# A change to a kernel

A Trainium2 kernel in raw Bass. Each change is traced through the code before it is run; then its result is given, and at the end why.

## The inputs

From the reference program:

~~~python
D_MODEL = 1024
BATCH = 1
SEQ = 128
DEPTH = 2
DEC_BATCH = 1
DEC_SEQ = 2048
PAST_LEN = 128
GRID_W = 64
D_MIX = D_MODEL
BRANCH_W = D_MIX // 4
Q_BLOCK = 128
ROPE_THETA = 10000.0
EPS = 1e-6
MLA_V = 64
MLA_HEADS = BRANCH_W // MLA_V
MLA_NOPE = 64
MLA_ROPE = 32
MLA_QK = MLA_NOPE + MLA_ROPE
MLA_Q_RANK = 192
MLA_KV_RANK = 128
MLA_W = MLA_HEADS * MLA_V
SSD_P = 64
SSD_HEADS = BRANCH_W // SSD_P
SSD_W = SSD_HEADS * SSD_P
SSD_GROUPS = 2
SSD_N = 64
SSD_CONV = 3
SSD_CHUNK = 128
SSD_CONV_CH = SSD_W + 2 * SSD_GROUPS * SSD_N
CF_W = BRANCH_W
CF_K = 31
GQA_HD = 64
GQA_HEADS = BRANCH_W // GQA_HD
GQA_KV_HEADS = 2
GQA_W = GQA_HEADS * GQA_HD
SPLITS = (MLA_Q_RANK, MLA_KV_RANK, MLA_ROPE, MLA_W,
          SSD_CONV_CH, 2 * SSD_HEADS, SSD_W,
          CF_W, CF_W, CF_W,
          GQA_W, GQA_KV_HEADS * GQA_HD, GQA_KV_HEADS * GQA_HD, GQA_W)
IN_W = sum(SPLITS)
kernel_name = 'hybrid_diffusion_mla_ssd_conformer_gqa'
~~~

The reference program's inputs, by name, type and shape:

~~~text
x_prompt: float32 [1, 128, 1024]
x_sample: float32 [1, 2048, 1024]
cache_mla_ckv: float32 [1, 2, 128, 128]
cache_mla_krope: float32 [1, 2, 128, 32]
cache_gqa_k: float32 [1, 2, 128, 2, 64]
cache_gqa_v: float32 [1, 2, 128, 2, 64]
state_ssd: float32 [1, 2, 2, 4, 64, 64]
c: float32 [1, 1024]
c_ctx: float32 [1024]
w_mod: float32 [2, 1024, 3072]
b_mod: float32 [2, 3072]
norm_g: float32 [2, 1024]
w_in: float32 [2, 1024, 2920]
w_out: float32 [2, 1024, 1024]
mla_q_norm_g: float32 [2, 192]
mla_w_uq: float32 [2, 192, 384]
mla_kv_norm_g: float32 [2, 128]
mla_w_ukv: float32 [2, 128, 512]
mla_q_head_g: float32 [2, 96]
mla_k_head_g: float32 [2, 96]
ssd_conv_w: float32 [2, 3, 512]
ssd_conv_b: float32 [2, 512]
ssd_dt_bias: float32 [2, 2, 4]
ssd_a_log: float32 [2, 2, 4]
ssd_d: float32 [2, 4]
ssd_norm_g: float32 [2, 256]
cf_conv_w: float32 [2, 31, 256]
cf_conv_b: float32 [2, 256]
cf_ln_g: float32 [2, 256]
cf_ln_b: float32 [2, 256]
gqa_q_g: float32 [2, 64]
gqa_k_g: float32 [2, 64]
~~~

## The kernel

This version passes the check below. Parts that the changes do not touch are left out, as marked.

~~~python
from contextlib import ExitStack
import numpy as np
import concourse.bass as bass
from concourse import mybir
F32 = mybir.dt.float32
F32R = mybir.dt.float32r
I32 = mybir.dt.int32
ALU = mybir.AluOpType
ACT = mybir.ActivationFunctionType
AX = mybir.AxisListType
P = 128
D = 1024
# ... lines 13 to 16 left out
NT = NLAT + 1
CTX = NT - 1
NSLOT = NT + 1
EPS = 1e-6
# ... lines 21 to 28 left out
QR, KVR, ROPE, NOPE, QK, HD = 192, 128, 32, 64, 96, 64
NH = 8
# ... lines 31 to 44 left out
    ctx = np.concatenate([np.ones((P, ROPE)), np.zeros((P, ROPE)), np.ones((P, HD)), np.zeros((P, HD))], 1)
    return np.concatenate([lat, ctx], 0).astype(np.float32)
RT = 2 * ROPE + 2 * HD
START = 1
class Chain:
    def __init__(self, eng, sem, per=0, n=0):
        self.eng, self.sem, self.base, self.per, self.k = eng, sem, n * per if per else 0, per, 0
    def __call__(self, ins):
        self.k += 1
        ins.then_inc(self.sem, 1)
        self.eng.wait_ge(self.sem, self.base + self.k + START)
    def go(self, ins):
        self.k += 1
        ins.then_inc(self.sem, 1)
    def settle(self):
        self.eng.wait_ge(self.sem, self.base + self.k + START)
    def tile(self, n):
        assert self.k in (0, self.per), (self.sem, self.k)
        self.base, self.k = n * self.per, 0
    def end(self):
        assert self.k in (0, self.per), (self.sem, self.k)
# ... lines 66 to 71 left out
def emit(ins, sem, eng, value):
    ins.then_inc(sem, 1)
    eng.wait_ge(sem, value + START)
def rsqrt_steps(dve, step, y, v, t):
    step(dve.tensor_scalar(y.bitcast(I32), v.bitcast(I32), -0.5, 1597463007.0, ALU.mult, ALU.add))
    for _ in range(3):
        step(dve.scalar_tensor_tensor(t, y, -0.5, y, ALU.mult, ALU.mult))
        step(dve.tensor_tensor(t, t, v, ALU.mult))
        step(dve.scalar_tensor_tensor(y, t, 1.5, y, ALU.add, ALU.mult))
# ... lines 81 to 83 left out
class Scope:
    def __init__(self, nc, x, tag):
        self.nc, self.x, self.tag, self.sems = nc, x, tag, []
    def sb(self, name, shape, dt=F32):
        return self.x.enter_context(self.nc.sbuf_tensor(f"{self.tag}_{name}", shape, dt))
    def ps(self, name, shape):
        return self.x.enter_context(self.nc.psum_tensor(f"{self.tag}_{name}", shape, F32))
    def sem(self, name):
        self.sems.append(self.x.enter_context(self.nc.semaphore(f"{self.tag}_{name}")))
        return self.sems[-1]
    def start(self):
        for sem in self.sems:
            self.nc.gpsimd.sem_clear(sem)
            self.nc.gpsimd.sem_inc(sem, START)
        self.nc.all_engine_barrier()
    def block(self):
        self.start()
        return self.x.enter_context(self.nc.Block())
# ... lines 102 to 105 left out
        block = s.block()
        @block.gpsimd
        def _(pool):
            step = Chain(pool, made)
            step(pool.memset(K.ident[:, :], 0.0))
            step(pool.affine_select(out=K.ident[:, :], in_=K.ident[:, :], compare_op=ALU.not_equal, fill=1.0,
                                    base=0, pattern=[[-1, P]], channel_multiplier=1))
            step(pool.memset(K.ident2[:, :], 0.0))
            for base in (0, -HD):
                step(pool.affine_select(out=K.ident2[:, :], in_=K.ident2[:, :], compare_op=ALU.not_equal,
                                        fill=1.0, base=base, pattern=[[-1, HD]], channel_multiplier=1))
            step(pool.memset(K.ones[:, :], 1.0))
            for m, (cm, pat, base) in enumerate([(1, -1, -1), (-1, 1, -1), (-1, 1, 0), (1, -1, 0)]):
                step(pool.affine_select(out=K.tri[:, m, :], in_=K.ones[:, :], compare_op=ALU.is_ge, fill=0.0,
                                        base=base, pattern=[[pat, P]], channel_multiplier=cm))
def modulation_phase(nc, A, K, S, W):
    RING, NB = 4, 6
# ... lines 123 to 129 left out
        rows = s.sb("rows", [HD + 2, DEPTH, NB // 2, 512])
# ... lines 131 to 134 left out
        pt = s.ps("pt", [P, 2 * DC, 2])
        pg = s.ps("pg", [P, 512])
        small, cond, tanhed, silued, rowed, turned, kept, spread, gated, dch = (
            s.sem(n) for n in ("small", "cond", "tanhed", "silued", "rowed", "turned", "kept", "spread", "gated", "dch"))
        loaded = [s.sem(f"loaded{i}") for i in range(RING)]
        used, zeroed, stored = s.sem("used"), s.sem("zeroed"), s.sem("stored")
        zeros = s.sb("zeros", [QK - HD, NSLOT * P])
        block = s.block()
# ... lines 143 to 174 left out
        def _(pool):
            pool.memset(zeros[:, :], 0.0).then_inc(zeroed, 1)
# ... lines 177 to 201 left out
        def _(act):
            act.wait_ge(cond, 32 + START)
            act.activation(th[:, :, :], cc[:, :, :], ACT.Tanh, scale=0.5).then_inc(tanhed, 1)
            for i in range(4 * DEPTH):
                act.wait_ge(spread, i + 1 + START)
                l, k, h = i // 4, i // 2 % 2, i % 2
                act.activation(gate[:, 2 * l + k, 512 * h:512 * (h + 1)], pg[:, :], ACT.Copy, scale=0.5).then_inc(gated, 1)
# ... lines 209 to 240 left out
GROUP = 2 * P
NGRP = LAT // GROUP
XC_CTX, YC_CTX = LAT + 1, LAT + KW // 2
# ... lines 244 to 247 left out
    at = 0
# ... lines 249 to 255 left out
        self.loaded = [self.s.sem(f"loaded{i}") for i in range(4)]
# ... lines 257 to 270 left out
def channels_phase(nc, A, K, S, l, xin, W):
    hi, lo, hi_next, lo_next = W.hi[0], W.lo[0], W.hi[1], W.lo[1]
    with ExitStack() as x:
# ... lines 274 to 278 left out
        XB = [s.sb(f"XB{i}", [P, 4, 2 + GROUP]) for i in range(2)]
        XY, XH = (W.raw[i][:, :].rearrange("p (f t) -> p f t", f=4) for i in (2, 3))
# ... lines 281 to 285 left out
        bank = [s.ps(f"b{i}", [P, 2, GROUP]) for i in range(6)]
# ... lines 287 to 290 left out
        block = s.block()
# ... lines 292 to 354 left out
        def _(pool):
            pool.memset(XB[0][:, :, 0:2], 0.0).then_inc(q["padded"], 1)
        @block.tensor
        def _(pe):
# ... lines 359 to 373 left out
            for g in range(NGRP + 1):
# ... lines 375 to 378 left out
                for i in range(4):
# ... lines 380 to 382 left out
                    for f in range(2):
                        cols = slice((2 * i + f) * P, (2 * i + f + 1) * P)
                        for c in range(DC):
                            if g == 0 and i == 0 and f == 0:
                                pe.wait_ge(q["w_lo"], c + 1 + START)
                            H, L = hh[g % 2][:, 0:n, c, :], hl[g % 2][:, 0:n, c, :]
# ... lines 389 to 490 left out
                def step(ins):
                    left[0] -= 1
                    if left[0]:
                        rms(ins)
                    else:
                        ins.then_inc(q["r_ready"], 1)
# ... lines 497 to 570 left out
def gates_phase(nc, A, K, S, l, W):
# ... lines 572 to 574 left out
    WIN = ALL // 2 + ALL % 2
    with ExitStack() as x:
# ... lines 577 to 590 left out
        block = s.block()
# ... lines 592 to 621 left out
        def _(pool):
            for n in range(NT):
                if n >= 2:
                    pool.wait_ge(q["done"], 2 * (n - 1) + START)
                pool.dma_start(ht[n % 2][:, :, :, :].rearrange("p s c t -> p s (c t)"), S.HT[n, :, :, :]).then_inc(ht_loaded[n % 2], 16)
        @block.tensor
        def _(pe):
            for n in range(NT):
                pe.wait_ge(ht_loaded[n % 2], 16 * loads(n))
                for h in range(2):
                    k = 2 * n + h
                    if k >= 8:
                        pe.wait_ge(q["gt_ready"], k - 7 + START)
                    cols = slice(h * HB, (h + 1) * HB)
                    for c in range(DC):
                        H, L = ht[n % 2][:, 0, c, :], ht[n % 2][:, 1, c, :]
                        pe.matmul(b[k % 8][:, :], H, hi[:, c, cols], start=(c == 0), stop=False)
                        pe.matmul(b[k % 8][:, :], H, lo[:, c, cols], start=False, stop=False)
                        mm = pe.matmul(b[k % 8][:, :], L, hi[:, c, cols], start=False, stop=(c == DC - 1))
                    mm.then_inc(q["done"], 1)
        @block.scalar
        def _(act):
            for k in range(2 * NT):
                act.wait_ge(q["done"], k + 1 + START)
                if k >= 2:
                    act.wait_ge(q["gt_ready"], k - 1 + START)
                act.activation(TH[k % 2][:, :], b[k % 8][:, :], ACT.Tanh, scale=0.5).then_inc(q["tanh_ready"], 1)
                if k % 2 and 6 <= k < 6 + 2 * DC:
                    c = (k - 6) // 2
                    act.wait_ge(q[f"next_loaded{c % 2}"], 16 * len(HEADS) * (c // 2 + 1) + START)
                    split_high(act, hi_next, W.raw[c % 2], c, wide, q["next_hi"])
# ... lines 653 to 693 left out
def heads_phase(nc, A, K, S, l, W):
    hi, lo = W.hi[0], W.lo[0]
    NE = A_G + NDT
    with ExitStack() as x:
        s = Scope(nc, x, f"head{l}")
        wuq = s.sb("wuq", [QK, 2, 4 * QK])
        wukv = s.sb("wukv", [P, 4 * P])
# ... lines 701 to 709 left out
        ss, v, r, tmp = (s.sb(n, [P, 16]) for n in ("ss", "v", "r", "tmp"))
        krss = [s.sb(f"krss{i}", [P, 1]) for i in range(2)]
        ql = s.sb("ql", [P, QR])
        ck = s.sb("ck", [P, KVR])
        LT = s.sb("LT", [P, 3, P])
        qsq = s.sb("qsq", [P, 4, QK])
        KV = s.sb("KV", [P, 4, P])
# ... lines 717 to 726 left out
        KST = s.sb("KST", [QK, 2, 4, P], F32R)
        GST = s.sb("GST", [P, 3, 2, P], F32R)
# ... lines 729 to 736 left out
        block = s.block()
        @block.sync
        def _(sp):
# ... lines 740 to 751 left out
            for n in range(NT + 2):
                if n < NT:
                    rows = slice(n * P, (n + 1) * P)
# ... lines 755 to 799 left out
        def _(pool):
            for n in range(NT):
                if n >= 2:
                    pool.wait_ge(q["t3_done"], n - 1 + START)
                pool.dma_start(ht[n % 2][:, :, :, :].rearrange("p s c t -> p s (c t)"), S.HT[n, :, :, :]).then_inc(ht_loaded[n % 2], 16)
        @block.tensor
        def _(pe):
            def project(n, out, a, e):
                for c in range(DC):
                    H, L = ht[n % 2][:, 0, c, :], ht[n % 2][:, 1, c, :]
# ... lines 810 to 847 left out
        def _(act):
            def square(out, src, n, total):
                return act.activation(out, src, ACT.Square, scale=float(n) ** -0.5, accum_out=total)
            for n in range(NT + 2):
# ... lines 852 to 861 left out
                if 1 <= n <= NT:
# ... lines 863 to 866 left out
                    act.activation(ksq[:, :, :], bK[:, :].rearrange("p (h d) -> p h d", h=4)[:, :, 0:NOPE], ACT.Square,
                                   scale=float(QK) ** -0.5).then_inc(q["sq_ready"], 1)
# ... lines 869 to 888 left out
        def _(dve):
# ... lines 890 to 917 left out
            def heads(m):
                def rows(a, b_, w_):
                    return r[:, a:b_].unsqueeze(2).broadcast_to([P, b_ - a, w_])
                def gain(ap, i, h):
# ... lines 922 to 946 left out
            def lows(m):
                dve.wait_ge(q["qst_ready"], m + 1 + START)
                dve.tensor_tensor(QST[:, 1, :, :], bQ[0:QK, :].rearrange("p (h t) -> p h t", h=4), QST[:, 0, :, :].bitcast(F32),
                                  ALU.subtract).then_inc(q["qlow_ready"], 1)
                dve.wait_ge(q["kst_ready"], m + 1 + START)
                dve.tensor_tensor(KST[:, 1, :, :], bR[0:QK, :].rearrange("p (h t) -> p h t", h=4), KST[:, 0, :, :].bitcast(F32),
                                  ALU.subtract).then_inc(q["klow_ready"], 1)
                dve.wait_ge(q["gst_ready"], m + 1 + START)
                dve.tensor_tensor(GST[:, :, 1, :], bG[:, 0:3 * P].rearrange("p (k t) -> p k t", k=3), GST[:, :, 0, :].bitcast(F32),
                                  ALU.subtract).then_inc(q["glow_ready"], 1)
            for n in range(NT + 2):
# ... lines 958 to 960 left out
                    latents(n)
                if 1 <= n <= NT:
# ... lines 963 to 1059 stand in the diff
    with ExitStack() as x:
        s = Scope(nc, x, f"scan{l}")
        n8 = [P, NT, 8]
        X = s.sb("X", [P, 4, NT * P + 2])
        XT = s.sb("XT", [P, NT, 3 * P])
        Z = s.sb("Z", [P, NT, W4])
        xd = s.sb("xd", [P, NT, W4])
        SB = s.sb("SB", [P, NLAT, W4])
        SF = [s.sb(f"SF{i}", [P, W4]) for i in range(2)]
        SC = s.sb("SC", [P, 2, W4])
        R = [s.sb(f"R{i}", [P, 2, 4, P]) for i in range(NR)]
        L = [s.sb(f"L{i}", [P, 2, 4, P]) for i in range(2)]
        G = s.sb("G", [P, 2, 2, P])
        xw = [s.sb(f"xw{i}", [P, 4, HD]) for i in range(2)]
        xdt = [s.sb(f"xdt{i}", [P, 2, 4, HD]) for i in range(2)]
        T = s.sb("T", [P, 2, 4, HD])
        y = s.sb("y", [P, W4])
        OB = [s.sb(f"OB{i}", [P, W4]) for i in range(3)]
        fin = s.sb("fin", [P, 4, HD])
        dt, dA = s.sb("dt", n8), s.sb("dA", n8)
        t, u, d, e, g = (s.sb(n, n8) for n in ("t", "u", "d", "e", "g"))
        E = s.sb("E", [P, 6, NT, 4])
# ... lines 1082 to 1087 stand in the diff
        names = ("small skip_loaded zeroed s_loaded z_loaded x_loaded0 x_loaded1 x_loaded2 x_loaded3 t_ready u_ready ln_ready "
# ... lines 1089 to 1096 stand in the diff
        def piece(n):
            at = conv_at(n, 1)
            return next(i for i, (a, b) in enumerate(PIECES) if a <= at < b)
        def h4(ap):
            return ap.rearrange("p (h d) -> p h d", d=HD)
        def per_head(ap, w=HD):
            return ap.unsqueeze(2).broadcast_to([P, ap.shape[-1], w])
        def diagonal(ap, h):
            rows = slice(h // 2 * HD, h // 2 * HD + HD)
            return ap[rows, h * HD:(h + 1) * HD]
        @block.sync
        def _(sp):
            with nc.allow_non_contiguous_dma(reason="narrow rows"):
                sp.dma_start(dt[:, :, :], S.DT.rearrange("(n p) c -> p n c", p=P)).then_inc(q["small"], 16)
                sp.dma_start(bias[:, :], A["ssd_dt_bias"][l].rearrange("d h -> (d h)").partition_broadcast(P)).then_inc(q["small"], 16)
                sp.dma_start(al[:, :], A["ssd_a_log"][l].rearrange("d h -> (d h)").partition_broadcast(P)).then_inc(q["small"], 16)
                a, b = PIECES[0]
                sp.dma_start(X[:, :, a:b], S.XC[:, :, a:b].rearrange("f p t -> p f t")).then_inc(q["x_loaded0"], 16)
                sp.dma_start(dsk[:, :], A["ssd_d"][l].partition_broadcast(P)).then_inc(q["skip_loaded"], 16)
                sp.wait_ge(q["zeroed"], 1 + START)
                for dr in range(2):
                    for grp in range(2):
                        sp.dma_start(si[:, dr, grp, grp * HD:(grp + 1) * HD],
                                     A["state_ssd"][0, l, dr, 2 * grp:2 * grp + 2].rearrange("h p n -> (h p) n")).then_inc(q["s_loaded"], 16)
# ... lines 1121 to 1127 stand in the diff
                if k == 1:
                    sp.wait_ge(q["fin_ready"], 1 + START)
                    for dr in range(2):
                        for grp in range(2):
                            sp.dma_start(A["new_state_ssd"][0, l, dr, 2 * grp:2 * grp + 2].rearrange("h p n -> (h p) n"),
                                         fin[:, 2 * dr + grp, :]).then_inc(q["f_stored"], 16)
# ... lines 1134 to 1139 stand in the diff
            zero(pool.memset(si[:, :, :, :], 0.0))
# ... lines 1141 to 1153 stand in the diff
                n = BACK[i]
                pe.wait_ge(q[f"x_loaded{piece(n)}"], 16 + START)
                if i >= 2:
                    pe.wait_ge(q["xt_ready"], i - 1 + START)
                at = i % 2 * 512
                for f in range(3):
                    mm = pe.transpose(pS[:, at + f * P:at + (f + 1) * P], X[:, f, cols(n)], K.ident[:, :])
                mm.then_inc(q["turned"], 1)
            def made_back(i):
# ... lines 1163 to 1165 left out
                pe.matmul(pM[i % 2][:, 0:W4], XT[:, BACK[i], 2 * P:3 * P], xw[i % 2][:, :, :].rearrange("p h d -> p (h d)"),
                          start=True, stop=True).then_inc(q["bst_done"], 1)
            def scores(k):
# ... lines 1169 to 1172 left out
                for grp in range(2):
                    rows = slice(grp * HD, (grp + 1) * HD)
                    mm = pe.matmul(pG[:, grp * 512:grp * 512 + P], X[rows, 2, cols(FWD[k])], X[rows, 3, cols(FWD[k])], start=True, stop=True)
                mm.then_inc(q["scores_done"], 1)
            def segments(k):
# ... lines 1178 to 1185 left out
                mm.then_inc(q["seg_done"], 1)
            def made(k):
                pe.wait_ge(q["xw_ready"], k + 1 + START)
                if k >= 2:
                    pe.wait_ge(q["s_ready"], k - 1 + START)
                pe.matmul(pM[k % 2][:, 0:W4], XT[:, FWD[k], 2 * P:3 * P], xw[k % 2][:, :, :].rearrange("p h d -> p (h d)"),
                          start=True, stop=True).then_inc(q["st_done"], 1)
            def carried(k):
                n = FWD[k]
                pe.wait_ge(q["s_ready"], k + START)
                pe.wait_ge(q["off_read"], k - 1 + START)
                pe.matmul(pO[:, 0:W4], X[:, 3, cols(n)], SF[k % 2][:, :], start=True, stop=True)
                pe.matmul(pO[:, W4:2 * W4], X[:, 3, cols(n)], SB[:, n, :], start=True, stop=True).then_inc(q["off_done"], 1)
# ... lines 1199 to 1214 stand in the diff
            turn(1)
            pe.wait_ge(q["s_loaded"], 64 + START)
            for i in range(4):
                mm = pe.transpose(pY[:, i * P:(i + 1) * P], si[:, i // 2, i % 2, :], K.ident[:, :])
            mm.then_inc(q["init_turned"], 1)
            pe.wait_ge(q["da_ready"], 1 + START)
            f4, b4 = dA[:, :, 0:4], dA[:, :, 4:8]
            for kind, (tri, steps) in enumerate(((K.tri[:, AFTER, :], f4), (K.tri[:, UPTO, :], f4), (K.tri[:, FROM, :], b4),
                                                 (K.ones[:, :], f4), (K.tri[:, BEFORE, :], b4), (K.ones[:, :], b4))):
                mm = pe.matmul(pO[:, kind * 4 * NT:(kind + 1) * 4 * NT], tri, steps, start=True, stop=True)
            mm.then_inc(q["sums_done"], 1)
            for i in range(NLAT):
# ... lines 1227 to 1235 stand in the diff
            segments(0)
            scores(0)
            pe.wait_ge(q["bs_ready"], NLAT + START)
# ... lines 1239 to 1248 left out
        def _(act):
# ... lines 1250 to 1254 left out
            def copy(i):
                act.wait_ge(q["turned"], i + 1 + START)
                act.activation(XT[:, BACK[i], :], pS[:, i % 2 * 512:i % 2 * 512 + 3 * P], ACT.Copy).then_inc(q["xt_ready"], 1)
            def skip(i):
                act.wait_ge(q["xt_ready"], i + 1 + START)
                for h in range(4):
# ... lines 1261 to 1266 stand in the diff
            act.activation(E[:, :, :, :], pO[:, 0:24 * NT], ACT.Exp).then_inc(q["factors_ready"], 1)
            act.wait_ge(q["skip_loaded"], 16 + START)
            for i in range(NT):
                if i >= 2:
# ... lines 1271 to 1277 stand in the diff
            ins.then_inc(q["fin_ready"], 1)
            for k in range(NT):
                act.wait_ge(q["seg_done"], k + 1 + START)
                if k >= 2:
# ... lines 1282 to 1287 stand in the diff
            dve.wait_ge(q["small"], 48 + START)
            step(dve.tensor_tensor(dt[:, :, :], dt[:, :, :], bias[:, :].unsqueeze(1).broadcast_to(n8), ALU.add))
            emit(dve.scalar_tensor_tensor(t[:, :, :], dt[:, :, :], -1.0, dt[:, :, :], ALU.mult, ALU.min), q["t_ready"], dve, 1)
            dve.wait_ge(q["u_ready"], 1 + START)
            emit(dve.tensor_scalar(u[:, :, :], t[:, :, :], 1.0, None, ALU.add), q["t_ready"], dve, 2)
# ... lines 1293 to 1310 left out
            def weigh_back(i):
# ... lines 1312 to 1315 left out
                dve.tensor_tensor(xw[i % 2][:, :, :], h4(XT[:, n, 0:W4]), per_head(wb[:, n, :]), ALU.mult).then_inc(q["bxw_ready"], 1)
            def update(new, old, decay, made_, done):
                for h in range(4):
                    ins = dve.scalar_tensor_tensor(diagonal(new, h), diagonal(old, h), decay[h // 2 * HD:h // 2 * HD + HD, h:h + 1],
                                                   diagonal(made_, h), ALU.mult, ALU.add)
                    if h == 3:
                        ins.then_inc(done, 1)
            def first_state(new, made_, done):
                for grp in range(2):
# ... lines 1325 to 1330 stand in the diff
                if i + 1 < NLAT:
                    weigh_back(i + 1)
                dve.wait_ge(q["bst_done"], i + 1 + START)
                if i == 0:
                    first_state(SC[:, 1, :], pM[0], q["bs_ready"])
                else:
# ... lines 1337 to 1342 stand in the diff
                    dve.wait_ge(q["xt_ready"], NT + START)
# ... lines 1344 to 1355 stand in the diff
                dve.tensor_tensor(G[:, :, :, :], banks.unsqueeze(1).broadcast_to([P, 2, 2, P]),
                                  K.tri[:, UPTO:FROM + 1, :].unsqueeze(2).broadcast_to([P, 2, 2, P]), ALU.mult).then_inc(q["gm_ready"], 1)
            weigh(0)
# ... lines 1359 to 1361 left out
            for k in range(NT):
                n, ctx = FWD[k], k == 0
                if not ctx:
                    dve.wait_ge(q["off_done"], k + START)
                    into = E[:, INTO:OUT + 1, n, :].unsqueeze(3).broadcast_to([P, 2, 4, HD])
                    dve.tensor_tensor(T[:, :, :, :], pO[:, :].rearrange("p (o h d) -> p o h d", o=2, h=4), into, ALU.mult).then_inc(q["off_read"], 1)
                dve.wait_ge(q["exp_ready"], 2 * k + 2 + START)
                dve.wait_ge(q["gm_ready"], k + 1 + START)
                Lv = L[k % 2][:, :, :, :].rearrange("p o (g r) i -> p (o g) r i", g=2)
                gm = G[:, :, :, :].rearrange("p o g i -> p (o g) i").unsqueeze(2).broadcast_to([P, 4, 2, P])
                dve.tensor_tensor(Lv, Lv, gm, ALU.mult).then_inc(q["M_ready"], 1)
                if not ctx:
                    dve.wait_ge(q["st_done"], k + 1 + START)
                    if k >= 2:
                        dve.wait_ge(q["s_ready"], k + START)
# ... lines 1377 to 1382 stand in the diff
                    masks(k + 1)
                if ctx:
# ... lines 1385 to 1396 stand in the diff
    NKT = NLAT + 1
    KEYS = NKT * P
    QB = 1024
    NSB = NH * LAT // QB
    PER = LAT // QB
    WIDE = LAT // 1024
    NT_Q = QB // P
    DVE_ADDS = list(range(1, NKT))
    NADD = len(DVE_ADDS)
    NPB = 5
# ... lines 1407 to 1410 left out
    with ExitStack() as x:
# ... lines 1412 to 1416 left out
        V = [s.sb(f"V{i}", [P, NKT, HD]) for i in range(2)]
# ... lines 1418 to 1441 left out
        block = s.block()
        def loads(h, part):
            first, rest = ((32, 80), (32, 16))[part]
# ... lines 1445 to 1448 left out
        def _(sp):
# ... lines 1450 to 1464 left out
            for B in range(NSB):
                h, b = divmod(B, PER)
                sp.wait_ge(q["o_ready"], 8 * B + 4 + START)
                for half in range(2):
                    if half:
                        sp.wait_ge(q["o_ready"], 8 * B + 8 + START)
                    rows = slice(b * QB + half * 512, b * QB + half * 512 + 512)
# ... lines 1472 to 1517 left out
        def _(pe):
# ... lines 1519 to 1552 left out
            def context_scores():
                pe.wait_ge(q["c_summed"], 4 + START)
                for h in range(NH):
                    rows = slice(0, QK if is_mla(h) else HD)
# ... lines 1557 to 1569 left out
            def max_row(B):
                mt, rows = (mtm, QK + 1) if is_mla(B // PER) else (mtg, 1)
# ... lines 1572 to 1661 left out
        def _(act):
            def row(B):
                h, b = divmod(B, PER)
                act.wait_ge(q["mrow_done"], B + 1 + START)
                at, to = (QK, Q1) if is_mla(h) else (0, Q2)
                act.activation(to[h % 2][at:at + 1, b * QB:(b + 1) * QB], p1[at:at + 1, :], ACT.Copy).then_inc(q["mrow_ready"], 1)
            def context_exp(hs):
                act.wait_ge(q["c_mx_ready"], 1 + START)
                for h in hs:
                    act.activation(cP[:, h, :], p1[:, h * P:(h + 1) * P], ACT.Exp, bias=cmx[:, h:h + 1],
                                   accum_out=csum[:, h:h + 1]).then_inc(q["c_e_ready"], 1)
# ... lines 1673 to 1777 left out
def output_phase(nc, A, K, S, l, xin, xout, W=None):
    with ExitStack() as x:
# ... lines 1780 to 1788 left out
        ct, cth, c1, sq = (s.sb(n, [P, 256]) for n in ("ct", "cth", "c1", "sq"))
        ng, lg, lb = (s.sb(n, [P, 256]) for n in ("ng", "lg", "lb"))
        G = [s.sb(f"G{i}", [P, D]) for i in range(2)]
        X = [s.sb(f"X{i}", [P, D]) for i in range(2)]
# ... lines 1793 to 1798 left out
        pY = [s.ps(f"pY{i}", [P, D]) for i in range(2)]
# ... lines 1800 to 1802 left out
        loaded = [s.sem(f"loaded{i}") for i in range(2)]
        x_loaded = [s.sem(f"x_loaded{i}") for i in range(2)]
        stored = [s.sem(f"stored{i}") for i in range(2)]
        og_ready, t_done, ot_ready, y_done, y_ready, dch, tch, gains, halved, ct_done, sq_ready, c_ready, cth_ready = (
            s.sem(n) for n in ("og_ready", "t_done", "ot_ready", "y_done", "y_ready", "dve_steps", "scaled", "gains",
                               "halved", "ct_done", "sq_ready", "c_ready", "cth_ready"))
        block = s.block()
# ... lines 1810 to 1819 left out
        def _(sp):
            def load(n, par):
                rows = bass.ds(n * P, P)
# ... lines 1823 to 1907 left out
        def _(act):
            def square(n, par, cnt):
                act.wait_ge(loaded[par], cnt * 48 + 48 + START)
                emit(act.activation(sq[:, :], O[par][:, 512:768], ACT.Square, accum_out=vv[:, 0:1]), sq_ready, act, n + 1)
                act.wait_ge(c_ready, n + 1 + START)
                emit(act.activation(cth[:, :], ct[:, :], ACT.Tanh), cth_ready, act, n + 1)
            square(0, 0, 0)
            for c in range(DC):
                act.wait_ge(w_loaded[c % len(raw)], 16 * (c // len(raw)) + 16 + START)
                act.activation(wh[:, c, :], raw[c % len(raw)][:, :], ACT.Copy).then_inc(w_high, 1)
            square(1, 1, 0)
            def body(n, par, j, more, ahead):
                act.wait_ge(t_done, n + 1 + START)
                act.wait_ge(y_done, (0 if isinstance(n, int) and n < 2 else n - 1) + START)
                act.activation(oTh[par][:, :, :], pT[par][:, :], ACT.Copy).then_inc(ot_ready, 1)
                if more and not (isinstance(n, int) and n == 0):
                    square(n + 1, 1 - par, j + par)
            walk(act, body)
# ... lines 1926 to 1980 left out
        def _(pool):
            gated = Chain(pool, pg_ready, 2)
            def gates(n, par, cnt):
                pool.wait_ge(loaded[par], cnt * 48 + 48 + START)
                pool.wait_ge(t_done, (0 if isinstance(n, int) and n < 2 else n - 1) + START)
                gated.tile(n)
                for g0, o0 in ((0, 0), (768, 256)):
                    gated(pool.tensor_tensor(og[par][:, g0:g0 + 256], G[par][:, g0:g0 + 256], O[par][:, o0:o0 + 256], ALU.mult))
            gates(0, 0, 0)
            gates(1, 1, 0)
            def body(n, par, j, more, ahead):
                if ahead:
                    gates(n + 2, par, j + 1)
            walk(pool, body)
# ... lines 1995 to 2016 left out
        self.KM = dram("KM", 2, 4, QK, NSLOT * P)
        self.QG = dram("QG", 2, 2, 2, HD, NT * P)
        self.KG = dram("KG", 2, 2, HD, NSLOT * P)
        self.V = dram("V", NH, P, NSLOT, HD)
# ... lines 2021 to 2031 left out
        def sb(name, shape):
            return x.enter_context(nc.sbuf_tensor(name, shape, F32))
        self.ident = sb("ident", [P, P])
        self.ident2 = sb("ident2", [P, HD])
        self.ones = sb("ones", [P, P])
        self.tri = sb("tri", [P, 4, P])
# ... lines 2038 to 2040 left out
def build(nc, A):
    S = Scratch(nc)
    with ExitStack() as x:
        K = Persistent(nc, x)
        constants_phase(nc, K, S)
        weights = ExitStack()
        W = InputWeights(nc, weights, 0)
        modulation_phase(nc, A, K, S, W)
        for l in range(DEPTH):
            xin = A["x"] if l == 0 else S.X1
            xout = A["y"] if l == DEPTH - 1 else S.X1
            with ExitStack() as second:
                W.add_parts(second)
                channels_phase(nc, A, K, S, l, xin, W)
# ... lines 2055 to 2061 stand in the diff
                W = InputWeights(nc, weights, l + 1)
                output_phase(nc, A, K, S, l, xin, xout, W)
            else:
# ... lines 2065 to 2073 left out
    A, feeds = {}, {}
    for n, shape in INPUTS.items():
        A[n] = nc.dram_tensor(f"in_{n}", shape, F32, kind="ExternalInput").ap()
        feeds[f"in_{n}"] = np.ascontiguousarray(arrays[n])
    for n, shape in OUTPUTS.items():
        A[n] = nc.dram_tensor(f"out_{n}", shape, F32, kind="ExternalOutput").ap()
# ... lines 2080 to 2083 left out
~~~

## The check

Each version is built for the chip and then run in the instruction-level simulator with its race detector on. The run must end, and the outputs must be finite and agree with the reference within bounds. A version can fail by a data race, a semaphore race, a deadlock, NaN or inf, wrong values, a read of memory that it has not written, or a refusal by the build. The simulator fills memory that was never written with NaN and refuses most reads of bytes that still belong to an earlier tile.

## Change 1, to the kernel above

~~~diff
--- before.py
+++ after.py
@@ -963,97 +963,11 @@
                     heads(n - 1)
                 if n >= 2:
                     lows(n - 2)
-def cache_phase(nc, A, K, S, l):
-    with ExitStack() as x:
-        s = Scope(nc, x, f"cache{l}")
-        wukv = s.sb("wukv", [P, 4 * P])
-        kg = s.sb("kg", [P, QK])
-        ck = s.sb("ck", [P, KVR])
-        kr = s.sb("kr", [P, ROPE])
-        gk = s.sb("gk", [P, 2, HD])
-        gv = s.sb("gv", [P, 2, HD])
-        ckT = s.sb("ckT", [P, P])
-        KV = s.sb("KV", [P, 4, P])
-        sq = s.sb("sq", [P, 4, NOPE])
-        sqr = s.sb("sqr", [P, ROPE])
-        krss = s.sb("krss", [P, 1])
-        ss, v, r, tmp = (s.sb(n, [P, 4]) for n in ("ss", "v", "r", "tmp"))
-        KN = s.sb("KN", [P, 4, QK])
-        KST = s.sb("KST", [QK, 2, 4, P], F32R)
-        GST = s.sb("GST", [HD, 2, 2, P], F32R)
-        pt, pkv, pk, pgk = (s.ps(n, [P, 512]) for n in ("pt", "pkv", "pk", "pgk"))
-        loaded, turned, copied, kv_done, sq_ready, kn_ready, kt_done, st_ready, low_ready, stored, ach, dch = (
-            s.sem(n) for n in ("loaded", "turned", "copied", "kv_done", "sq_ready", "kn_ready", "kt_done",
-                               "st_ready", "low_ready", "stored", "act_steps", "dve_steps"))
-        block = s.block()
-        @block.sync
-        def _(sp):
-            with nc.allow_non_contiguous_dma(reason="broadcast gain"):
-                sp.dma_start(ck[:, :], A["cache_mla_ckv"][0, l]).then_inc(loaded, 16)
-                sp.dma_start(kr[:, :], A["cache_mla_krope"][0, l]).then_inc(loaded, 16)
-                sp.dma_start(gk[:, :, :], A["cache_gqa_k"][0, l]).then_inc(loaded, 16)
-                sp.dma_start(gv[:, :, :], A["cache_gqa_v"][0, l]).then_inc(loaded, 16)
-                sp.dma_start(wukv[:, :], A["mla_w_ukv"][l]).then_inc(loaded, 16)
-                sp.dma_start(kg[:, :], A["mla_k_head_g"][l].partition_broadcast(P)).then_inc(loaded, 16)
-            sp.wait_ge(loaded, 96 + START)
-            for rep in range(2):
-                sp.dma_start(S.V[4 + rep:NH:2, :, 0, :].rearrange("h p d -> p h d"), gv[:, :, :]).then_inc(stored, 16)
-            sp.wait_ge(sq_ready, 1 + START)
-            sp.dma_start(S.V[0:4, :, 0, :].rearrange("h p d -> p h d"), KV[:, :, NOPE:P]).then_inc(stored, 16)
-            sp.wait_ge(low_ready, 2 + START)
-            sp.dma_start(S.KM[:, :, :, 0:P].rearrange("s h r t -> r (s h) t"),
-                         KST[:, :, :, :].rearrange("r s h t -> r (s h) t").bitcast(F32)).then_inc(stored, 16)
-            sp.dma_start(S.KG[:, :, :, 0:P].rearrange("o s r t -> r (o s) t"),
-                         GST[:, :, :, :].rearrange("r o s t -> r (o s) t").bitcast(F32)).then_inc(stored, 16)
-            sp.wait_ge(stored, 80 + START)
-        @block.tensor
-        def _(pe):
-            pe.wait_ge(loaded, 96 + START)
-            pe.transpose(pt[:, 0:P], ck[:, :], K.ident[:, :]).then_inc(turned, 1)
-            pe.wait_ge(copied, 1 + START)
-            pe.matmul(pkv[:, :], ckT[:, :], wukv[:, :], start=True, stop=True).then_inc(kv_done, 1)
-            for h in range(2):
-                pe.transpose(pgk[0:HD, h * P:(h + 1) * P], gk[:, h, :], K.ident[:, :])
-            pe.wait_ge(kn_ready, 1 + START)
-            for h in range(4):
-                mm = pe.transpose(pk[0:QK, h * P:(h + 1) * P], KN[:, h, :], K.ident[:, :])
-            mm.then_inc(kt_done, 1)
-        @block.scalar
-        def _(act):
-            step = Chain(act, ach)
-            act.wait_ge(loaded, 96 + START)
-            act.wait_ge(turned, 1 + START)
-            emit(act.activation(ckT[:, :], pt[:, 0:P], ACT.Copy), copied, act, 1)
-            act.wait_ge(kv_done, 1 + START)
-            step(act.activation(KV[:, :, :], pkv[:, :], ACT.Copy))
-            step(act.activation(sqr[:, :], kr[:, :], ACT.Square, accum_out=krss[:, :]))
-            emit(act.activation(sq[:, :, :], KV[:, :, 0:NOPE], ACT.Square), sq_ready, act, 1)
-            act.wait_ge(kt_done, 1 + START)
-            step(act.activation(KST[:, 0, :, :], pk[0:QK, :], ACT.Copy))
-            emit(act.activation(GST[:, :, 0, :], pgk[0:HD, 0:2 * P].rearrange("p (o t) -> p o t", o=2), ACT.Copy), st_ready, act, 1)
-        @block.vector
-        def _(dve):
-            step = Chain(dve, dch)
-            dve.wait_ge(sq_ready, 1 + START)
-            step(dve.tensor_reduce(ss[:, :], sq[:, :, :], AX.X, ALU.add))
-            step(dve.tensor_scalar(ss[:, :], ss[:, :], krss[:, 0:1], None, ALU.add))
-            step(dve.tensor_scalar(v[:, :], ss[:, :], 1.0 / QK, EPS, ALU.mult, ALU.add))
-            rsqrt_steps(dve, step, r[:, :], v[:, :], tmp[:, :])
-            step(dve.tensor_tensor(KN[:, :, 0:NOPE], KV[:, :, 0:NOPE], r[:, :].unsqueeze(2).broadcast_to([P, 4, NOPE]), ALU.mult))
-            step(dve.tensor_tensor(KN[:, :, NOPE:QK], kr[:, :].unsqueeze(1).broadcast_to([P, 4, ROPE]),
-                                   r[:, :].unsqueeze(2).broadcast_to([P, 4, ROPE]), ALU.mult))
-            emit(dve.tensor_tensor(KN[:, :, :], KN[:, :, :], kg[:, :].unsqueeze(1).broadcast_to([P, 4, QK]), ALU.mult),
-                 kn_ready, dve, 1)
-            dve.wait_ge(st_ready, 1 + START)
-            dve.tensor_tensor(KST[:, 1, :, :], pk[0:QK, :].rearrange("p (h t) -> p h t", h=4), KST[:, 0, :, :].bitcast(F32),
-                              ALU.subtract).then_inc(low_ready, 1)
-            dve.tensor_tensor(GST[:, :, 1, :], pgk[0:HD, 0:2 * P].rearrange("p (o t) -> p o t", o=2), GST[:, :, 0, :].bitcast(F32),
-                              ALU.subtract).then_inc(low_ready, 1)
 def scan_phase(nc, A, K, S, l):
     W4 = 4 * HD
     AFTER, BEFORE, UPTO, FROM = range(4)
     LEFT, INTO, OUT, WHOLE, LEFT_B, WHOLE_B = range(6)
-    NR = 6
+    NR = 3
     BACK = [CTX] + list(range(NLAT - 1, -1, -1))
     FWD = [CTX] + list(range(NLAT))
     PIECES = [(1537, NT * P + 2), (1025, 1537), (513, 1025), (1, 513)]
@@ -1082,6 +996,11 @@
         wf, wb = s.sb("wf", [P, NT, 4]), s.sb("wb", [P, NT, 4])
         bias, al, dsk = s.sb("bias", [P, 8]), s.sb("al", [P, 8]), s.sb("dsk", [P, 4])
         si = s.sb("si", [P, 2, 2, P])
+        c = {n: s.sb(f"c_{n}", shape) for n, shape in (("wukv", [P, 4 * P]), ("kg", [P, QK]), ("ck", [P, KVR]), ("kr", [P, ROPE]),
+             ("gk", [P, 2, HD]), ("gv", [P, 2, HD]), ("ckT", [P, P]), ("KV", [P, 4, P]), ("sq", [P, 4, NOPE]), ("sqr", [P, ROPE]),
+             ("krss", [P, 1]), ("ss", [P, 4]), ("v", [P, 4]), ("r", [P, 4]), ("tmp", [P, 4]), ("KN", [P, 4, QK]))}
+        KST = s.sb("KST", [QK, 2, 4, P], F32R)
+        GST = s.sb("GST", [HD, 2, 2, P], F32R)
         pS, pG = s.ps("pS", [P, 1024]), s.ps("pG", [P, 1024])
         pO, pY, pM0, pM1 = (s.ps(n, [P, 512]) for n in ("pO", "pY", "pM0", "pM1"))
         pM = (pM0, pM1)
@@ -1089,8 +1008,10 @@
                  "init_turned init_ready da_ready sums_done factors_ready weights_ready turned xt_ready xd_ready "
                  "bxw_ready bst_done bs_ready scores_done seg_done R_ready exp_ready gm_ready M_ready xw_ready xdt_ready st_done "
                  "s_ready off_done off_read y_done y_read ob_ready fin_turned fin_ready f_stored dve_steps "
-                 "stored0 stored1 stored2").split()
+                 "stored0 stored1 stored2 c_loaded c_turned c_copied c_kv_done c_sq_ready c_kn_ready c_kt_done c_st_ready c_low_ready "
+                 "c_stored c_act_steps c_dve_steps").split()
         q = {n: s.sem(n) for n in names}
+        pt, pgk, pkv, pk = pG[:, 0:P], pG[0:HD, P:3 * P], pG[:, 512:1024], pO[0:QK, :]
         block = s.block()
         def cols(n):
             return slice(conv_at(n, 1), conv_at(n, 1) + P)
@@ -1121,7 +1042,25 @@
             for i in range(1, 4):
                 a, b = PIECES[i]
                 sp.dma_start(X[:, :, a:b], S.XC[:, :, a:b].rearrange("f p t -> p f t")).then_inc(q[f"x_loaded{i}"], 16)
+                if i == 1:
+                    with nc.allow_non_contiguous_dma(reason="broadcast gain"):
+                        sp.dma_start(c["ck"][:, :], A["cache_mla_ckv"][0, l]).then_inc(q["c_loaded"], 16)
+                        sp.dma_start(c["kr"][:, :], A["cache_mla_krope"][0, l]).then_inc(q["c_loaded"], 16)
+                        sp.dma_start(c["gk"][:, :, :], A["cache_gqa_k"][0, l]).then_inc(q["c_loaded"], 16)
+                        sp.dma_start(c["gv"][:, :, :], A["cache_gqa_v"][0, l]).then_inc(q["c_loaded"], 16)
+                        sp.dma_start(c["wukv"][:, :], A["mla_w_ukv"][l]).then_inc(q["c_loaded"], 16)
+                        sp.dma_start(c["kg"][:, :], A["mla_k_head_g"][l].partition_broadcast(P)).then_inc(q["c_loaded"], 16)
             sp.dma_start(Z[:, :, :], S.G[:, 256:512].rearrange("(n p) c -> p n c", p=P)).then_inc(q["z_loaded"], 16)
+            sp.wait_ge(q["c_loaded"], 96 + START)
+            for o in range(2):
+                sp.dma_start(S.V[4 + o:NH:2, :, 0, :].rearrange("h p d -> p h d"), c["gv"][:, :, :]).then_inc(q["c_stored"], 16)
+            sp.wait_ge(q["c_sq_ready"], 1 + START)
+            sp.dma_start(S.V[0:4, :, 0, :].rearrange("h p d -> p h d"), c["KV"][:, :, NOPE:P]).then_inc(q["c_stored"], 16)
+            sp.wait_ge(q["c_low_ready"], 2 + START)
+            sp.dma_start(S.KM[:, :, :, 0:P].rearrange("s h r t -> r (s h) t"),
+                         KST[:, :, :, :].rearrange("r s h t -> r (s h) t").bitcast(F32)).then_inc(q["c_stored"], 16)
+            sp.dma_start(S.KG[:, :, :, 0:P].rearrange("o s r t -> r (o s) t"),
+                         GST[:, :, :, :].rearrange("r o s t -> r (o s) t").bitcast(F32)).then_inc(q["c_stored"], 16)
             for k, n in enumerate(FWD):
                 sp.wait_ge(q["ob_ready"], k + 1 + START)
                 sp.dma_start(S.O[n * P:(n + 1) * P, 512:768], OB[k % 3][:, :]).then_inc(q[f"stored{k % 3}"], 16)
@@ -1134,6 +1073,7 @@
             for i in range(3):
                 sp.wait_ge(q[f"stored{i}"], 16 * len(FWD[i::3]) + START)
             sp.wait_ge(q["f_stored"], 64 + START)
+            sp.wait_ge(q["c_stored"], 80 + START)
         @block.gpsimd
         def _(pool):
             zero = Chain(pool, q["zeroed"])
@@ -1141,13 +1081,6 @@
             zero(pool.memset(SB[:, :, :], 0.0))
             zero(pool.memset(SC[:, :, :], 0.0))
             zero(pool.memset(SF[0][:, :], 0.0))
-            pool.wait_ge(q["da_ready"], 1 + START)
-            for k, n in enumerate(FWD):
-                if k >= NR:
-                    pool.wait_ge(q["seg_done"], k - NR + 1 + START)
-                steps = dA[:, n, :].rearrange("p (o h) -> p o h", o=2).unsqueeze(3).broadcast_to([P, 2, 4, P])
-                emit(pool.tensor_tensor(R[k % NR][:, :, :, :], K.tri[:, UPTO:FROM + 1, :].unsqueeze(2).broadcast_to([P, 2, 4, P]),
-                                        steps, ALU.mult), q["R_ready"], pool, k + 1)
         @block.tensor
         def _(pe):
             def turn(i):
@@ -1199,16 +1132,10 @@
             def products(k):
                 pe.wait_ge(q["M_ready"], k + 1 + START)
                 pe.wait_ge(q["xdt_ready"], k + 1 + START)
-                if k == 0:
-                    pe.wait_ge(q["xd_ready"], NT + START)
-                elif k == 1:
-                    pe.wait_ge(q["ob_ready"], 1 + START)
-                else:
-                    pe.wait_ge(q["y_read"], k - 1 + START)
+                pe.wait_ge(q["y_read"], k + START)
                 for h in range(4):
                     at = slice(h * HD, (h + 1) * HD)
-                    pe.matmul(pY[:, at], K.ident[:, :], xd[:, FWD[k], at], start=True, stop=False)
-                    pe.matmul(pY[:, at], L[k % 2][:, 0, h, :], xdt[k % 2][:, 0, h, :], start=False, stop=False)
+                    pe.matmul(pY[:, at], L[k % 2][:, 0, h, :], xdt[k % 2][:, 0, h, :], start=True, stop=False)
                     mm = pe.matmul(pY[:, at], L[k % 2][:, 1, h, :], xdt[k % 2][:, 1, h, :], start=False, stop=True)
                 mm.then_inc(q["y_done"], 1)
             turn(0)
@@ -1227,9 +1154,24 @@
                 if i + 2 < NT:
                     turn(i + 2)
                 made_back(i)
+                if i == 1:
+                    pe.wait_ge(q["c_loaded"], 96 + START)
+                    pe.transpose(pt, c["ck"][:, :], K.ident[:, :])
+                    for o in range(2):
+                        mm = pe.transpose(pgk[:, o * P:(o + 1) * P], c["gk"][:, o, :], K.ident[:, :])
+                    mm.then_inc(q["c_turned"], 1)
+                elif i == 3:
+                    pe.wait_ge(q["c_copied"], 1 + START)
+                    pe.matmul(pkv, c["ckT"][:, :], c["wukv"][:, :], start=True, stop=True).then_inc(q["c_kv_done"], 1)
+                elif i == 9:
+                    pe.wait_ge(q["c_kn_ready"], 1 + START)
+                    for h in range(4):
+                        mm = pe.transpose(pk[:, h * P:(h + 1) * P], c["KN"][:, h, :], K.ident[:, :])
+                    mm.then_inc(q["c_kt_done"], 1)
             pe.wait_ge(q["bs_ready"], NLAT - 1 + START)
             made(0)
             pe.wait_ge(q["s_ready"], 1 + START)
+            pe.wait_ge(q["c_low_ready"], 2 + START)
             for i in range(4):
                 mm = pe.transpose(pG[:, i * P:(i + 1) * P], SC[:, i // 2, i % 2 * P:(i % 2 + 1) * P], K.ident[:, :])
             mm.then_inc(q["fin_turned"], 1)
@@ -1261,6 +1203,23 @@
                     at = slice(h * HD, (h + 1) * HD)
                     ins = act.activation(xd[:, BACK[i], at], XT[:, BACK[i], at], ACT.Copy, scale=dsk[:, h:h + 1])
                 ins.then_inc(q["xd_ready"], 1)
+            def rows(k):
+                if k >= NR:
+                    act.wait_ge(q["seg_done"], k - NR + 1 + START)
+                for dr, tri in ((0, UPTO), (1, FROM)):
+                    for h in range(4):
+                        at = 4 * dr + h
+                        ins = act.activation(R[k % NR][:, dr, h, :], K.tri[:, tri, :], ACT.Copy, scale=dA[:, FWD[k], at:at + 1])
+                ins.then_inc(q["R_ready"], 1)
+            def steps(k):
+                n = FWD[k]
+                if k >= 2:
+                    act.wait_ge(q["y_done"], k - 1 + START)
+                for dr in range(2):
+                    for h in range(4):
+                        ins = act.activation(xdt[k % 2][:, dr, h, :], XT[:, n, h * HD:(h + 1) * HD], ACT.Copy,
+                                             scale=dt[:, n, 4 * dr + h:4 * dr + h + 1])
+                ins.then_inc(q["xdt_ready"], 1)
             copy(0)
             copy(1)
             act.wait_ge(q["sums_done"], 1 + START)
@@ -1271,7 +1230,25 @@
                     copy(i)
                 if i >= 1:
                     skip(i - 1)
+                if i == 3:
+                    act.wait_ge(q["c_turned"], 1 + START)
+                    act.activation(c["ckT"][:, :], pt, ACT.Copy).then_inc(q["c_copied"], 1)
+                elif i == 5:
+                    small_ = Chain(act, q["c_act_steps"])
+                    act.wait_ge(q["c_kv_done"], 1 + START)
+                    small_(act.activation(c["KV"][:, :, :], pkv, ACT.Copy))
+                    small_(act.activation(c["sqr"][:, :], c["kr"][:, :], ACT.Square, accum_out=c["krss"][:, :]))
+                    emit(act.activation(c["sq"][:, :, :], c["KV"][:, :, 0:NOPE], ACT.Square), q["c_sq_ready"], act, 1)
+                elif i == 7:
+                    rows(0)
+                elif i == 9:
+                    rows(1)
+                elif i == 12:
+                    act.wait_ge(q["c_kt_done"], 1 + START)
+                    act.activation(KST[:, 0, :, :], pk, ACT.Copy)
+                    act.activation(GST[:, :, 0, :], pgk.rearrange("p (o t) -> p o t", o=2), ACT.Copy).then_inc(q["c_st_ready"], 1)
             skip(NT - 1)
+            steps(0)
             act.wait_ge(q["fin_turned"], 1 + START)
             for i in range(4):
                 ins = act.activation(fin[:, i, :], pG[:, i * P + i % 2 * HD:i * P + i % 2 * HD + HD], ACT.Copy)
@@ -1282,6 +1259,10 @@
                     act.wait_ge(q["y_done"], k - 1 + START)
                 for dr in range(2):
                     act.activation(L[k % 2][:, dr, :, :], pS[:, dr * 512:(dr + 1) * 512], ACT.Exp).then_inc(q["exp_ready"], 1)
+                if k + 2 < NT:
+                    rows(k + 2)
+                if k + 1 < NT:
+                    steps(k + 1)
         @block.vector
         def _(dve):
             step = Chain(dve, q["dve_steps"])
@@ -1325,6 +1306,25 @@
                     rows, at = slice(grp * HD, (grp + 1) * HD), slice(2 * grp * HD, (2 * grp + 2) * HD)
                     ins = dve.tensor_copy(new[rows, at], made_[rows, at])
                 ins.then_inc(done, 1)
+            def cache_keys():
+                small_ = Chain(dve, q["c_dve_steps"])
+                ss, v, r, KN = c["ss"], c["v"], c["r"], c["KN"]
+                dve.wait_ge(q["c_sq_ready"], 1 + START)
+                small_(dve.tensor_reduce(ss[:, :], c["sq"][:, :, :], AX.X, ALU.add))
+                small_(dve.tensor_scalar(ss[:, :], ss[:, :], c["krss"][:, 0:1], None, ALU.add))
+                small_(dve.tensor_scalar(v[:, :], ss[:, :], 1.0 / QK, EPS, ALU.mult, ALU.add))
+                rsqrt_steps(dve, small_, r[:, :], v[:, :], c["tmp"][:, :])
+                small_.go(dve.tensor_tensor(KN[:, :, 0:NOPE], c["KV"][:, :, 0:NOPE], r[:, :].unsqueeze(2).broadcast_to([P, 4, NOPE]), ALU.mult))
+                small_(dve.tensor_tensor(KN[:, :, NOPE:QK], c["kr"][:, :].unsqueeze(1).broadcast_to([P, 4, ROPE]),
+                                         r[:, :].unsqueeze(2).broadcast_to([P, 4, ROPE]), ALU.mult))
+                dve.tensor_tensor(KN[:, :, :], KN[:, :, :], c["kg"][:, :].unsqueeze(1).broadcast_to([P, 4, QK]),
+                                  ALU.mult).then_inc(q["c_kn_ready"], 1)
+            def cache_lows():
+                dve.wait_ge(q["c_st_ready"], 1 + START)
+                dve.tensor_tensor(KST[:, 1, :, :], pk.rearrange("p (h t) -> p h t", h=4), KST[:, 0, :, :].bitcast(F32),
+                                  ALU.subtract).then_inc(q["c_low_ready"], 1)
+                dve.tensor_tensor(GST[:, :, 1, :], pgk.rearrange("p (o t) -> p o t", o=2), GST[:, :, 0, :].bitcast(F32),
+                                  ALU.subtract).then_inc(q["c_low_ready"], 1)
             weigh_back(0)
             for i in range(NLAT):
                 n = BACK[i]
@@ -1337,6 +1337,10 @@
                     if i >= 2:
                         dve.wait_ge(q["bs_ready"], i + START)
                     update(SB[:, n - 1, :], SB[:, n, :], E[:, WHOLE_B, n, :], pM[i % 2], q["bs_ready"])
+                if i == 6:
+                    cache_keys()
+                elif i == 12:
+                    cache_lows()
             def weigh(k):
                 n = FWD[k]
                 if k == 0:
@@ -1344,12 +1348,7 @@
                     dve.wait_ge(q["bst_done"], NLAT + START)
                 if k >= 2:
                     dve.wait_ge(q["st_done"], k - 1 + START)
-                    dve.wait_ge(q["y_done"], k - 1 + START)
-                xs = h4(XT[:, n, 0:W4])
-                dve.tensor_tensor(xw[k % 2][:, :, :], xs, per_head(wf[:, n, :]), ALU.mult).then_inc(q["xw_ready"], 1)
-                dve.tensor_tensor(xdt[k % 2][:, :, :, :], xs.unsqueeze(1).broadcast_to([P, 2, 4, HD]),
-                                  dt[:, n, :].rearrange("p (o h) -> p o h", o=2).unsqueeze(3).broadcast_to([P, 2, 4, HD]),
-                                  ALU.mult).then_inc(q["xdt_ready"], 1)
+                dve.tensor_tensor(xw[k % 2][:, :, :], h4(XT[:, n, 0:W4]), per_head(wf[:, n, :]), ALU.mult).then_inc(q["xw_ready"], 1)
             def masks(k):
                 dve.wait_ge(q["scores_done"], k + 1 + START)
                 banks = pG[:, :].rearrange("p (g c) -> p g c", g=2)[:, :, 0:P]
@@ -1377,6 +1376,7 @@
                     update(SF[(k + 1) % 2], SF[k % 2], E[:, WHOLE, n, :], pM[k % 2], q["s_ready"])
                     dve.wait_ge(q["off_read"], k + START)
                     step(dve.tensor_tensor(T[:, 0, :, :], T[:, 0, :, :], T[:, 1, :, :], ALU.add))
+                    step(dve.tensor_tensor(T[:, 0, :, :], T[:, 0, :, :], h4(xd[:, n, :]), ALU.add))
                 if k + 1 < NT:
                     weigh(k + 1)
                     dve.wait_ge(q["M_ready"], k + 1 + START)
@@ -1385,12 +1385,11 @@
                     dve.wait_ge(q["z_loaded"], 16 + START)
                 dve.wait_ge(q["y_done"], k + 1 + START)
                 if ctx:
-                    total = pY[:, 0:W4]
-                else:
-                    total = y[:, :]
-                    emit(dve.tensor_tensor(y[:, :], pY[:, 0:W4], T[:, 0, :, :].rearrange("p h d -> p (h d)"), ALU.add), q["y_read"], dve, k)
+                    dve.wait_ge(q["xd_ready"], NT + START)
+                rest = xd[:, n, :] if ctx else T[:, 0, :, :].rearrange("p h d -> p (h d)")
+                emit(dve.tensor_tensor(y[:, :], pY[:, 0:W4], rest, ALU.add), q["y_read"], dve, k + 1)
                 dve.wait_ge(q[f"stored{k % 3}"], 16 * (k // 3) + START)
-                dve.scalar_tensor_tensor(OB[k % 3][:, :], total, 0.5, Z[:, n, :], ALU.mult, ALU.mult).then_inc(q["ob_ready"], 1)
+                dve.scalar_tensor_tensor(OB[k % 3][:, :], y[:, :], 0.5, Z[:, n, :], ALU.mult, ALU.mult).then_inc(q["ob_ready"], 1)
 def conv_at(n, half):
     return LAT + 2 * half if is_ctx(n) else n * P + half
 def attention_phase(nc, A, K, S, l):
@@ -2055,7 +2054,6 @@
                 gates_phase(nc, A, K, S, l, W)
             heads_phase(nc, A, K, S, l, W)
             weights.close()
-            cache_phase(nc, A, K, S, l)
             scan_phase(nc, A, K, S, l)
             attention_phase(nc, A, K, S, l)
             if l + 1 < DEPTH:
~~~

### Trace

1. Hunks in order.
- H1: `cache_phase` removed; `NR` 6 to 3 (`R` slots).
- H2: SBUF `c[...]`, `KST`, `GST` added to the scan.
- H3: twelve `c_*` semaphores; `pt = pG[:, 0:128]`, `pgk = pG[0:64, 128:384]` (pG bank 0), `pkv = pG[:, 512:1024]` (pG bank 1), `pk = pO[0:96, :]`.
- H4, H5: SP loads the cache, stores V, KM, KG, waits `c_stored`.
- H6: the Pool loop writing `R` goes, with its `da_ready` and `seg_done` waits.
- H7: `products` waits `y_read >= k + START`; the `xd` matmul and the `xd_ready`, `ob_ready` waits go.
- H8: PE cache work at i = 1, 3, 9; `c_low_ready` wait.
- H9 to H11: ACT `rows`, `steps`, cache work at i = 3, 5, 12.
- H12, H13: DVE `cache_keys` (i = 6), `cache_lows` (i = 12).
- H14 to H16: `xdt` leaves `weigh`; DVE adds `xd`; `y_read` on every k.
- H17: call removed.

2. Sizes. DEC_SEQ 2048 gives NLAT = 16, NT = 17, so every loop index used exists. `R` drops 3 × 4096 = 12288 bytes per partition. Added: 2048 + 384 + 512 + 128 + 512 + 512 + 512 + 2048 + 1024 + 128 + 4 + 64 + 1536 = 9412, plus KST 4096 and GST 2048, 15556 in all. Net growth is 3268 bytes; the full total needs left-out lines. No new PSUM.

3. Counts. Six loads give `c_loaded` 96; five stores give `c_stored` 80; `c_low_ready` gets two increments. All match their waits. The KG store reads `GST` and the KM store reads `KST` after `c_low_ready >= 2 + START`.

4. pG bank 0. PE at i = 1 writes `pt` and both halves of `pgk`, and `c_turned` rides on the last transpose; the Trainium skill (PSUM — Partial Sum Buffer) says matmuls complete in program order. Does ACT's read of `pt` at i = 3 meet a PE write? After `c_turned`, the next write to this bank is the SC transposes, behind `pe.wait_ge(q["c_low_ready"], 2 + START)`. `pkv` at i = 3 is bank 1 and waits `c_copied`. ACT reads `pgk` at i = 12; DVE reads it only after `c_st_ready`, which sits on that ACT read.

5. pG bank 1. ACT copies `pkv` after `c_kv_done` and waits on its own chain. `scores(0)` writes column 512 later, after `c_low_ready`, which descends from `c_sq_ready`.

6. pO as `pk`. The sums land in `pO[:, 0:408]` and ACT's Exp into `E` reads them. Can PE at i = 9 overwrite them early? It waits `c_kn_ready`, which follows `c_sq_ready`, emitted by ACT after the Exp. DVE's `update` used `E` from i = 1. The overwrite is later. `carried(1)` writes pO after the `c_low_ready` wait.

7. KST high copy. `act.activation(KST[:, 0, :, :], pk, ACT.Copy)` has lost its `step` and carries no increment; `c_st_ready` is on the next ACT instruction. Is the DVE read of `KST[:, 0]` and `pk` covered? The two copies touch disjoint buffers, so no wait is needed between them. The PSUM page calls the ScalarE queue strict FIFO and says engine-attached increments fire on completion; completion order for ScalarE the Trainium skill does not say outright. The signal is an engine increment on a later instruction of the same in-order queue, not a sequencer nop. A residual risk, not a shown fault.

8. `cache_keys`. Steps 1 to 3, then ten in `rsqrt_steps`, k = 13. `small_.go` makes 14 with no wait; the next writes `KN[:, :, 64:96]`, disjoint from `0:64`, both reading `r` settled at 13. `small_` then waits 15 + START, which needs both. The in-place multiply follows. `kr`, `kg` are loaded: `c_sq_ready` descends from `c_turned`, hence `c_loaded`. ACT's read of `kr` inherits the same order.

9. Deadlock in the backward loop. ACT i = 3 needs PE i = 1, whose `turn(3)` needs `xt_ready` 2 (copies 0, 1). PE i = 3 needs `c_copied` (ACT i = 3). ACT i = 5 does `copy(5)`, turned at PE i = 3, then `c_kv_done`. DVE i = 6 needs ACT i = 5. PE i = 9 needs DVE i = 6, which needs `bst_done` 7. ACT i = 12 needs `turn(12)` at PE i = 10 and `c_kt_done`. DVE i = 12 needs `bst_done` 13: PE i = 12 runs `turn(14)`, wanting `xt_ready` 13, given by `copy(12)` ahead of ACT's cache work. ACT's `copy(13)` was turned at PE i = 11. No cycle. SP blocks on `c_low_ready` only after issuing every load.

10. `rows`. `dA` is read without `da_ready`; ACT waited `sums_done`, which PE raises after `da_ready`. `rows(0)`, `rows(1)` fill slots 0, 1. At k = 0, `rows(2)` fills slot 2. At k = 1, `rows(3)` reuses slot 0 and waits `seg_done` 1; at k = 14, `rows(16)` reuses slot 1 and waits 14, so `segments(13)` is done. The waits in `segments` are left out; `R_ready` still counts one per k, and `rows(k + 1)` is issued before ACT waits `seg_done` k + 2.

11. `steps`. `steps(0)` reads XT after `skip(16)` waited `xt_ready` 17; `dt` is final if written before `dA`, lines left out. `steps(1)` fills slot 1. `steps(2)` at k = 1 waits `y_done` 1, so `products(0)` has left slot 0. Could that wait cycle? `products(0)` needs `M_ready` 1, `xdt_ready` 1, `y_read` 0, none of which depend on ACT at k = 1. `steps(16)` waits 15. `xdt_ready` stays one per k.

12. pY. `products(k)` waits k increments, so DVE's read at k − 1 is complete. For k = 0 the wait is met at once; the earlier pY contents (initial states) are read on left-out lines, and the dropped `xd_ready` wait came from ACT, unrelated to them on the printed lines. Each head's group opens with `start=True` and closes before the next.

13. `xd`, `T`, `y`. DVE waits `xd_ready` 17 at k = 0, before every use. The new `step` follows a settled step. `y` at k = 1 is written after the `OB` op of k = 0 read it; between them come `step` waits on DVE's own chain. `emit` settles `y` before `OB` reads it, and settles the read of `T` before the next write. The sum is unchanged: products + T0 + T1 + xd.

14. Forecast. No printed line gives a certain fault. The riskiest new access is DVE reading `KST[:, 0]` and `pk`, closed by `dve.wait_ge(q["c_st_ready"], 1 + START)`; next come the pY first write and SBUF growth. A pass is expected.

Verdict before the run: it passes the check (chance of passing: 70 in 100).

### Result

The version passed the check. It also gave the right result on a Trainium2 chip.

## Why change 1 passed

A near version failed with a data race:

~~~text
PsumBankConflict: PSUM bank conflict (core 0): Activation READ(scan0_pG) and the earlier PE WRITE(scan0_pG) both use PSUM bank 2, partitions 0-31, and nothing orders them: the earlier instruction is PE instruction #3948 and engine Activation is only synchronized with PE instructions through #3946.
Prior Instruction I-9267 :  PE Matmult out=[dt.float32@scan0_pG_set+256:[[1024, 64], [1, 128]]] in=[dt.float32@ident_set:[[128, 128], [1, 128]], dt.float32@scan0_c_gk_set+64:[[128, 128], [1, 64]]] start_tensor_calc=True stop_tensor_calc=True is_transpose=True tile_size=(128, 64) tile_position=(0, 0) 
[cut]
~~~

From that version to this one:

~~~diff
--- before.py
+++ after.py
@@ -1157,7 +1157,8 @@
                 if i == 1:
                     pe.wait_ge(q["c_loaded"], 96 + START)
-                    pe.transpose(pt, c["ck"][:, :], K.ident[:, :]).then_inc(q["c_turned"], 1)
+                    pe.transpose(pt, c["ck"][:, :], K.ident[:, :])
                     for o in range(2):
                         mm = pe.transpose(pgk[:, o * P:(o + 1) * P], c["gk"][:, o, :], K.ident[:, :])
+                    mm.then_inc(q["c_turned"], 1)
                 elif i == 3:
                     pe.wait_ge(q["c_copied"], 1 + START)
~~~

The tightest place is the first bank of `pG`, where the change puts both `pt = pG[:, 0:P]` and `pgk = pG[0:HD, P:3 * P]`: 384 fp32 columns inside one 512-column bank. PE writes `pt`, then two halves of `pgk`; ACT copies `pt` once `c_turned` arrives.

The deciding rule is in the Trainium skill (PSUM — Partial Sum Buffer): two engines on one bank × quadrant at once collide even on disjoint columns, so the guard goes by bank, not by address. The message applies the same rule.

The line that holds is `mm.then_inc(q["c_turned"], 1)` after the `for o in range(2)` loop. The same page says matmuls complete in program order, so this increment covers all three transposes.

The near version put the increment on the `pt` transpose. ACT was then synchronized only through #3946, two PE instructions short of #3948. The printed writer I-9267 reads `scan0_c_gk_set+64` into `scan0_pG_set+256`: the o = 1 transpose. The reader's instruction is cut; it is likely `act.activation(c["ckT"][:, :], pt, ACT.Copy)`. On a chip that overlap could raise `PSUM_COLLISION` and corrupt `ckT` (not run). The removed `cache_phase` signalled after the first transpose too, but there `pt` and `pgk` were separate 512-column PSUM tensors, and PE waited on `copied` before the `pgk` transposes.

The trace in hindsight. Step 4 decided it: it placed `pt` and `pgk` in one bank and saw `c_turned` on the last transpose. Step 14 ranked the `KST[:, 0]` read as riskiest and left this bank out; the near version failed on this bank.

Steps 2, 10, 11 and 12 rested on left-out lines: the SBUF total, the `segments` waits, the order of `dt` and `dA`, the first readers of pY. The build settles the space doubt; the check raised nothing on the others or on step 7. One right chip result does not prove the ScalarE completion order that step 7 assumed.

To carry over. When a merge packs formerly separate PSUM tensors into one bank, check that the semaphore a reader waits on covers every PE write into that bank × quadrant that PE issues before it waits for the reader, not only the write of the columns it reads.
